# A change to a kernel

A Trainium2 kernel in Tile for eight cores. Each change is traced through the code before it is run; then its result is given, and at the end why.

## The inputs

From the reference program:

~~~python
D_MODEL = 2048
BATCH = 1
SEQ = 256
DEPTH = 1
HEAD_DIM = 128
A_HEADS = 12
DILATED_PATTERNS = ((128, 1), (512, 4), (2048, 16))
B_HEADS = 8
M_HEADS = 4
M_HEAD_DIM = 256
MEM_LEN = 256
A_WIDTH = A_HEADS * HEAD_DIM
B_WIDTH = B_HEADS * HEAD_DIM
M_WIDTH = M_HEADS * M_HEAD_DIM
N_BRANCH = 3
BLK = 128
REL_BUCKETS = 32
REL_MAX_DIST = 2048
EPS = 1e-6
IN_WIDTHS = (A_WIDTH, A_WIDTH, A_WIDTH, A_WIDTH,
             B_WIDTH, B_WIDTH, B_WIDTH, B_WIDTH, B_HEADS,
             M_WIDTH, M_WIDTH, N_BRANCH * D_MODEL)
IN_COLS = 4 * A_WIDTH + 4 * B_WIDTH + B_HEADS + 2 * M_WIDTH + N_BRANCH * D_MODEL
kernel_name = "hybrid_gated_dilated_fox_memory_block"
_drawn_inputs = setup_float32
def setup_float32(seed: int = 0) -> dict:
    key = jax.random.key(0)
    ks = jax.random.split(key, 20)
    f32 = jnp.float32
    def gain(k, shape):
        return 1.0 + 0.02 * jax.random.normal(k, shape, f32)
    return {
        "x": jax.random.normal(ks[0], (BATCH, SEQ, D_MODEL), f32),
        "mem": jax.random.normal(ks[1], (BATCH, MEM_LEN, D_MODEL), f32),
        "norm_g": gain(ks[2], (DEPTH, D_MODEL)),
        "mem_norm_g": gain(ks[3], (DEPTH, D_MODEL)),
        "w_in": jax.random.normal(ks[4], (DEPTH, D_MODEL, IN_COLS), f32) * D_MODEL ** -0.5,
        "b_forget": jnp.linspace(2.0, 6.0, B_HEADS, dtype=f32)[None]
                    + 0.1 * jax.random.normal(ks[5], (DEPTH, B_HEADS), f32),
        "b_gate": 0.02 * jax.random.normal(ks[6], (DEPTH, N_BRANCH, D_MODEL), f32),
        "rel_bias": 0.1 * jax.random.normal(ks[7], (REL_BUCKETS, A_HEADS), f32),
        "q_norm_a": gain(ks[8], (DEPTH, HEAD_DIM)),
        "k_norm_a": gain(ks[9], (DEPTH, HEAD_DIM)),
        "q_norm_b": gain(ks[10], (DEPTH, HEAD_DIM)),
        "k_norm_b": gain(ks[11], (DEPTH, HEAD_DIM)),
        "q_norm_m": gain(ks[12], (DEPTH, M_HEAD_DIM)),
        "k_norm_m": gain(ks[13], (DEPTH, M_HEAD_DIM)),
        "w_mem_kv": jax.random.normal(ks[14], (DEPTH, D_MODEL, 2 * M_WIDTH), f32) * D_MODEL ** -0.5,
        "w_proj_a": jax.random.normal(ks[15], (DEPTH, A_WIDTH, D_MODEL), f32) * A_WIDTH ** -0.5,
        "w_proj_b": jax.random.normal(ks[16], (DEPTH, B_WIDTH, D_MODEL), f32) * B_WIDTH ** -0.5,
        "w_proj_m": jax.random.normal(ks[17], (DEPTH, M_WIDTH, D_MODEL), f32) * M_WIDTH ** -0.5,
        "w_out": jax.random.normal(ks[18], (DEPTH, D_MODEL, D_MODEL), f32) * D_MODEL ** -0.5,
    }
def setup_float32(seed=0):
    import zlib
    import numpy as np
    out = dict(_drawn_inputs(seed))
    spreads = {}
    factors = {'norm_g': 8.0,
     'mem_norm_g': 8.0,
     'b_gate': 8.0,
     'rel_bias': 8.0,
     'q_norm_a': 8.0,
     'k_norm_a': 8.0,
     'q_norm_b': 8.0,
     'k_norm_b': 8.0,
     'q_norm_m': 8.0,
     'k_norm_m': 8.0}
    for name, (base, spread) in spreads.items():
        noise = np.random.default_rng([zlib.crc32(name.encode()), seed]).standard_normal(out[name].shape)
        drawn = base * np.exp(spread * noise) if base else spread * noise
        out[name] = __import__('jax').numpy.asarray(drawn.astype(out[name].dtype))
    for name, factor in factors.items():
        out[name] = (out[name] * factor).astype(out[name].dtype)
    return out
def setup_inputs():
    return {k: jnp.asarray(v).astype(jnp.bfloat16) for k, v in setup_float32(0).items()}
~~~

## The kernel

This version passes the check below. Parts that the changes do not touch are left out, as marked.

~~~python
import math
import numpy as np
import ml_dtypes
from concourse import bass, mybir
from concourse.masks import make_identity
from concourse.replica_groups import get_cc_xor_peer_info
BF = mybir.dt.bfloat16
HF = mybir.dt.float16
F32 = mybir.dt.float32
ALU = mybir.AluOpType
ACTF = mybir.ActivationFunctionType
AX = mybir.AxisListType
GROUPS = [list(range(8))]
NEG = -1.0e30
MASK = -60000.0
EPS = 1e-6
KT = 16
def input_shard_spec():
    return {}
def _bias_basis():
    d = 255 - np.arange(512)
    dc = np.maximum(d, 1).astype(np.float32)
# ... lines 23 to 34 left out
def kernel(tc, ins, outs):
# ... lines 36 to 42 left out
    def inline(name, arr):
        return nc.inline_tensor(arr.view(np.uint8), name=name).bitcast(BF)
    oh_d = inline("c_oh", _bias_basis())
    scr_t = nc.dram_tensor("scr_t", [128, 768], HF)
    scr_f = nc.dram_tensor("scr_f", [3, 384], HF)
    from contextlib import ExitStack
    PE, ACT, DVE, POOL, SP = (
# ... lines 50 to 55 left out
    with ExitStack() as es:
# ... lines 57 to 62 left out
        def new_acc():
            return acc.tile([128, 512], F32, name="acc", tag="acc")
        def new_acc_h():
            return acc.tile([128, 1024], HF, name="acch", tag="acc")
        def new_att_h():
            return att.tile([128, 1024], BF, name="atth", tag="att")
        def new_tp(dt):
            return tpp.tile([128, 512 if dt == F32 else 1024], dt, name="tp", tag="tp")
        def new_att():
            return att.tile([128, 512], F32, name="att", tag="att")
# ... lines 73 to 75 left out
        xs = pool.tile([128, 2, 2048], BF, name="xs")
        ms = pool.tile([32, 2048], BF, name="ms")
        msn = pool.tile([32, 2048], HF, name="msn")
        tri = pool.tile([128, 5, 128], BF, name="tri")
        xres = pool.tile([128, 2, 256], BF, name="xres")
        RING = 14
        PACE = 4
        FREE = 12
        SLOT = 2304
        flight = []
        st = dict(next=0, issued=0, used=0)
        def paced(inst):
            if len(flight) >= FREE + PACE:
                tc.add_manual_dep(
# ... lines 90 to 94 left out
            if st.get("after"):
                tc.add_manual_dep(
# ... lines 97 to 104 left out
        def ring(nk, n, parts, late=0):
            chunks.append((nk, n, parts, late))
        def plain(f):
            chunks.append(f)
        def load_x(c, eng=nc.sync):
            paced(eng.dma_start(out=xs[:, :, c * 512 : (c + 1) * 512], in_=xv[:, :, c * 512 : (c + 1) * 512]))
# ... lines 111 to 128 left out
        AK = ((0, 6), (6, 11), (11, 16))
# ... lines 130 to 134 left out
        GORD = (1, 0, 2)
# ... lines 136 to 142 left out
        def wcols(name, k0, k1):
            return lambda: ins[name][0].rearrange("(kt p) c -> p kt c", p=128)[:, k0:k1, bass.ds(pid * 256, 256)]
# ... lines 145 to 160 left out
        def want():
            st["used"] += 1
            prefetch()
            return loaded[st["used"] - 1]
        def prefetch():
            while st["next"] < len(chunks) and (st["issued"] < max(st["used"], 1) - 1 + RING or callable(chunks[st["next"]])):
# ... lines 167 to 172 left out
                tile = pool.tile([128, SLOT], BF, name="W", tag="W", bufs=RING)
# ... lines 174 to 176 left out
                    def load(o=o, w=w, f=f, v=v, cuts=cuts):
                        for k0, k1 in zip(cuts, cuts[1:]):
                            paced(nc.sync.dma_start(out=v[:, k0:k1, o : o + w], in_=f()[:, k0:k1, :]))
# ... lines 180 to 185 left out
        ident = pool.tile([128, 128], BF, name="ident")
        make_identity(nc, ident[:])
        sm = pool.tile([46, 128], BF, name="sm")
# ... lines 189 to 191 left out
        tab = pool.tile([34, 12], BF, name="tab")
        gp.memset(tab[:], 1.0)
        gp.dma_start(out=tab[0:32, :], in_=ins["rel_bias"][:, :])
        oh = pool.tile([34, 384], BF, name="oh")
        gp.dma_start(out=oh[:], in_=oh_d[:, bass.ds(128 - r * 128, 384)])
        bfb = pool.tile([128, 8], BF, name="bfb")
# ... lines 198 to 210 left out
        eF = pool.tile([128, 2, 2, 8, 128], BF, name="eF")
# ... lines 212 to 224 left out
        SC = 32.0
        eps_x = pool.tile([128, 1], F32, name="eps_x")
        nc.vector.memset(eps_x[:], EPS / SC / SC)
        eps_h = pool.tile([128, 1], F32, name="eps_h")
        nc.vector.memset(eps_h[:], EPS)
        warm = pool.tile([128, 512], BF, name="warm")
        nc.vector.memset(warm[:], 0.0)
        def rsqrt(name, ss, n, mul, eps):
            y = pool.tile([128, n], F32, name=f"rq_{name}")
            nc.scalar.activation(y[:], ss, ACTF.Ln, scale=mul, bias=eps[:])
            nc.scalar.activation(y[:], y[:], ACTF.Exp, scale=-0.5)
            return y
# ... lines 237 to 239 left out
        cols = pool.tile([128, 46], F32, name="cols")
        identh = pool.tile([128, 128], HF, name="identh")
        nc.vector.tensor_copy(identh[:], ident[:])
        ones = pool.tile([128, 1], HF, name="ones")
        nc.vector.memset(ones[:], 1.0)
        junk = pool.tile([128, 2048], BF, name="junk")
        xT = pool.tile([128, KT, 256], HF, name="xT")
        mT = pool.tile([128, 256, KT], HF, name="mT")
        mT1 = pool.tile([128, 32, KT], HF, name="mT1")
        def transposed(k0, n):
            ps = new_tp(BF)
            if k0 == 0:
                small = new_att_h()
                nc.tensor.transpose(small[:, 0:16], sm[0:16, :], ident[0:16, 0:16])
                nc.vector.tensor_scalar(cols[:, 0:16], small[:, 0:16], 1.0 / SC, None, ALU.mult)
            v = ps[:].rearrange("p (k t) -> p k t", k=4)
            for kk in range(n):
                for t in range(2):
# ... lines 258 to 261 left out
                    )
            w = 1 if k0 == 0 else 2
            for kk in range(0, n, w):
                k = k0 + kk
                g = cols[:, k : k + w].unsqueeze(2).to_broadcast([128, w, 256])
                nc.vector.tensor_tensor(xT[:, k : k + w, :], v[:, kk : kk + w], g, ALU.mult)
        G = {
            "a": pool.tile([128, 7, 384], HF, name="G_a"),
            "b": pool.tile([128, 7, 256], HF, name="G_b"),
            "m": pool.tile([128, 7, 256], HF, name="G_m"),
# ... lines 272 to 274 left out
        def evac(eng, dst, src, rs):
            if eng == "v":
                nc.vector.tensor_scalar(dst, src, rs, None, ALU.mult)
            else:
                nc.scalar.activation(dst, src, ACTF.Copy, scale=rs)
        def slot(nm, s):
            return G[nm][:, s, :]
        def exchange(nm):
            g = G[nm]
            with tc.collective(
                replica_groups=GROUPS, shared_outs=[g[:, 3:6, :]], sems=1, alternate_barrier_sems=True
            ) as cc:
                (recv,) = cc.sems
                for arm in tc.SwitchCoreId([mybir.EngineType.Pool], n=128):
                    peer = get_cc_xor_peer_info(arm.logical, 1, node_id_4=arm.node_id_4)
                    rr = arm.logical % 2
                    m = peer.peer_dma_mask
                    kw = dict(remote_sem=recv, pid=peer.peer_pid, routing_id=peer.peer_routing_id, dma_engine_mask=m)
                    cc.remote_dma(g[:, 3, :], g[:, 6 - 6 * rr, :], **kw)
                    cc.remote_dma(g[:, 4:6, :], g[:, 1:3, :], **kw)
                    cc.wait_inc(recv, 2 * m.bit_count(), acquire=[g[:, 3:6, :]])
        def broadcast(dst, src):
            with tc.collective(replica_groups=GROUPS, shared_outs=[dst], sems=1) as cc:
                inc = cc.remote_dma_broadcast_einops(dst, src, remote_sem=cc.sems[0], repeat="R p f -> S p R f")
                cc.wait_inc(cc.sems[0], inc, acquire=[dst])
        frow = pool.tile([3, 384], HF, name="frow")
        T_A = pool.tile([128, 3, 256], HF, name="T_A")
        def bias_a():
            psf = new_att()
            tabm = pool.tile([34, 3], BF, name="tabm")
            nc.vector.tensor_copy(tabm[:], tab[:, bass.ds(p * 3, 3)])
            nc.tensor.matmul(psf[0:3, 0:384], tabm[:], oh[:], start=True, stop=True)
            nc.vector.tensor_scalar(frow[:], psf[0:3, 0:384], MASK, None, ALU.max)
        aBF, aBS = new_acc(), new_acc()
        ssx = pool.tile([128, 2, 4], F32, name="ssx")
        def x_chunk(c):
            if c == 0:
                transposed(0, 2)
                transposed(2, 2)
            else:
                transposed(4 * c, 4)
            for t in range(2):
                nc.scalar.activation(
                    junk[:, 0:512], xs[:, t, c * 512 : c * 512 + 512], ACTF.Square, accum_out=ssx[:, t, c : c + 1]
                )
        def b_first(W, c):
            for kk in range(4):
                for jj in range(2):
                    nc.tensor.matmul(
                        aBF[:, jj * 256 : jj * 256 + 256],
                        W[:, kk, jj * 128 : jj * 128 + 128],
                        xT[:, c * 4 + kk, :],
                        start=c == 0 and kk == 0 and jj == 0,
                        stop=c == 3 and kk == 3 and jj == 1,
                    )
        def b_second(W, c):
            for kk in range(4):
                for t in range(2):
                    nc.tensor.matmul(
                        aBS[:, t * 256 : t * 256 + 256],
                        xT[:, c * 4 + kk, t * 128 : t * 128 + 128],
                        W[:, kk, 256:512],
                        start=c == 0 and kk == 0 and t == 0,
                        stop=c == 3 and kk == 3 and t == 1,
                    )
        rbc = pool.tile([128, 256], F32, name="rbc")
        def rows_of_rs():
            rs16 = pool.tile([128, 2], HF, name="rs16")
            nc.vector.tensor_copy(rs16[:], rs_x[:])
            ps = new_att()
            for t in range(2):
                nc.tensor.matmul(
                    ps[:, t * 128 : t * 128 + 128],
                    rs16[:, t : t + 1].to_broadcast([128, 128]),
                    identh[:],
                    start=t == 0,
                    stop=t == 1,
                )
            nc.vector.tensor_copy(rbc[:], ps[:, 0:256])
        def evac_T(nm, t, c0, src):
            m = src.shape[1]
            tk = slice(t * 128, t * 128 + 128)
            nc.vector.tensor_tensor(
                G[nm][:, slotF[t], c0 * 128 : (c0 + m) * 128].rearrange("p (c q) -> p c q", q=128),
                src[:, :, tk],
                rbc[:, tk].unsqueeze(1).to_broadcast([128, m, 128]),
                ALU.mult,
            )
        ssm = pool.tile([32, 1], F32, name="ssm")
        rsm = pool.tile([32, 1], F32, name="rsm")
        def mem_stats():
            nc.scalar.activation(junk[0:32, :], ms[:], ACTF.Square, accum_out=ssm[:])
            nc.scalar.activation(rsm[:], ssm[:], ACTF.Ln, scale=1.0 / 2048, bias=eps_h[0:32, :])
            nc.scalar.activation(rsm[:], rsm[:], ACTF.Exp, scale=-0.5)
        def mem_transpose():
            ps = new_tp(HF)
            for kt in range(KT):
                nc.tensor.transpose(
                    ps[:, kt * 32 : kt * 32 + 32], msn[:, kt * 128 : kt * 128 + 128], identh[0:32, 0:32]
                )
            nc.vector.tensor_tensor(
                mT1[:].rearrange("p t k -> p k t"),
                ps[:, 0:512].rearrange("p (k t) -> p k t", k=KT),
                cols[:, 16:32].unsqueeze(2).to_broadcast([128, KT, 32]),
                ALU.mult,
            )
        prefetch()
        x_chunk(0)
        W = want()
# ... lines 384 to 387 left out
        W = want()
# ... lines 389 to 391 left out
        W = want()
        b_first(W, 2)
        b_second(W, 2)
        ssx2 = pool.tile([128, 2], F32, name="ssx2")
        nc.vector.tensor_reduce(ssx2[:], ssx[:], AX.X, ALU.add)
        rs_x = rsqrt("x", ssx2[:], 2, 1.0 / 2048 / SC / SC, eps_x)
        mem_stats()
        bias_a()
        W = want()
        b_first(W, 3)
        rows_of_rs()
        b_second(W, 3)
        for t in range(2):
            evac_T("b", t, 0, aBF[:].rearrange("p (c t) -> p c t", c=2))
            evac("s", slot("b", slotS[t]), aBS[:, t * 256 : t * 256 + 256], rs_x[:, t : t + 1])
        nc.vector.tensor_scalar(msn[:], ms[:], rsm[:], None, ALU.mult)
        exchange("b")
        gp.dma_start(out=scr_f[:, :], in_=frow[:])
        def small_vectors():
            pst = new_tp(BF)
            nc.tensor.transpose(pst[:, 0:46], sm[:, :], ident[0:46, 0:46])
            nc.vector.tensor_scalar(cols[:, 16:32], pst[:, 16:32], 1.0 / SC, None, ALU.mult)
            nc.vector.tensor_copy(cols[:, 32:46], pst[:, 32:46])
            for i, (a, b, s) in enumerate(((32, 33, 128), (34, 35, 128), (36, 38, 256), (37, 39, 256))):
                nc.vector.scalar_tensor_tensor(
                    gqk[:, i : i + 1], cols[:, a : a + 1], 1.0 / math.sqrt(s), cols[:, b : b + 1], ALU.mult, ALU.mult
                )
            nc.vector.tensor_scalar(bgh[:], cols[:, 40:46], 0.5, None, ALU.mult)
        gqk = pool.tile([128, 4], F32, name="gqk")
        bgh = pool.tile([128, 6], F32, name="bgh")
        lfe = pool.tile([128, 8, 16], HF, name="lfe")
        T_B = pool.tile([128, 2, 256], F32, name="T_B")
        def bias_b():
            lfm = pool.tile([128, 2, 2], HF, name="lfm")
            lfe0 = lfe[:, 0, :].rearrange("p (t h) -> p t h", t=2)
            nc.vector.tensor_copy(lfm[:], lfe0[:, :, bass.ds(p * 2, 2)])
            mk = tri[:].rearrange("p b c -> p (b c)")[:, bass.ds(384 - r * 128, 256)]
            psc = new_att()
            for i in range(2):
                for t in range(2):
                    nc.tensor.matmul(
                        psc[:, i * 256 + t * 128 : i * 256 + 256],
                        lfm[:, t, i : i + 1].to_broadcast([128, 128]),
                        tri[:, 0 : 2 - t, :],
                        start=t == 0,
                        stop=t == 1,
                    )
            nc.vector.tensor_tensor(
                T_B[:],
                mk.unsqueeze(1).to_broadcast([128, 2, 256]),
                psc[:].rearrange("p (h k) -> p h k", h=2),
                ALU.subtract,
            )
        everyO = {
            "a": pool.tile([128, 8, 3, 128], BF, name="eO_a"),
            "b": pool.tile([128, 8, 2, 128], BF, name="eO_b"),
            "m": pool.tile([128, 8, 2, 128], BF, name="eO_m"),
        }
        sent = {}
        coll = {}
        def send(dst, src, i):
            return coll["cc"].remote_dma_broadcast_einops(
                dst, src, remote_sem=coll["cc"].sems[i], repeat="R p f -> S p R f"
            )
        def attention(nm):
            g = G[nm]
            nch = 3 if nm == "a" else 2
            n = nch * 128
            nh = 1 if nm == "m" else nch
            dh = n // nh
            dk = dh // 128
            sq = pool.tile([128, 3 * n], HF, name="sq", tag="sq")
            gf = g[:, bass.ds(r * 3, 3), :].rearrange("p s n -> p (s n)")
            gz = g[:, bass.ds(r * 3 + 3, 1), :].squeeze(1)
            sqs = 1.0 / 64
            ss = pool.tile([128, 3 * nh], F32, name=f"ssh_{nm}")
            for i in range(3 * nh):
                sl = slice(i * dh, i * dh + dh)
                if i < nh:
                    nc.scalar.activation(sq[:, sl], gf[:, sl], ACTF.Square, scale=sqs, accum_out=ss[:, i : i + 1])
                else:
                    nc.vector.tensor_tensor_reduce(
                        sq[:, sl], gf[:, sl], gf[:, sl], sqs * sqs, 0.0, ALU.mult, ALU.add, ss[:, i : i + 1]
                    )
            V = pool.tile([128, 2, n], HF, name=f"V_{nm}")
            nc.vector.tensor_copy(V[:], g[:, bass.ds(4 - r * 3, 2), :])
            yield
            rs = rsqrt(nm, ss[:], 3 * nh, 1.0 / dh / sqs / sqs, eps_h)
            yield
            kn = pool.tile([128, 3, n], HF, name=f"kn_{nm}")
            knf = kn[:].rearrange("p s n -> p (s n)")
            for i in range(3 * nh):
                sl = slice(i * dh, i * dh + dh)
                nc.vector.tensor_scalar(knf[:, sl], gf[:, sl], rs[:, i : i + 1], None, ALU.mult)
            yield
            gi = {"a": 0, "b": 1, "m": 2}[nm]
            qT = pool.tile([128, nch, 128], HF, name=f"qT_{nm}")
            kT = pool.tile([128, nch, 256], HF, name=f"kT_{nm}")
            ps = new_acc_h() if nm == "m" else new_tp(HF)
            for c in range(nch):
                nc.tensor.transpose(ps[:, c * 128 : c * 128 + 128], kn[:, 0, c * 128 : c * 128 + 128], identh[:])
            if nm == "m":
                for c in range(2):
                    nc.vector.tensor_scalar(
                        qT[:, c, :], ps[:, c * 128 : c * 128 + 128], gqk[:, gi + c : gi + c + 1], None, ALU.mult
                    )
            else:
                nc.vector.tensor_scalar(
                    qT[:].rearrange("p c q -> p (c q)"), ps[:, 0:n], gqk[:, gi : gi + 1], None, ALU.mult
                )
            ps = new_acc_h() if nm == "m" else new_tp(HF)
            for c in range(nch):
                for t in range(2):
                    nc.tensor.transpose(
                        ps[:, c * 256 + t * 128 : c * 256 + t * 128 + 128],
                        kn[:, 1 + t, c * 128 : c * 128 + 128],
                        identh[:],
                    )
            nc.scalar.copy(kT[:].rearrange("p c q -> p (c q)"), ps[:, 0 : 2 * n])
            yield
            th = pool.tile([128, n], F32, name="th", tag="th", bufs=2)
            nc.vector.tensor_scalar(th[:], gz, -80.0, None, ALU.max)
            nc.scalar.activation(th[:], th[:], ACTF.Exp, scale=-1.0)
            nc.scalar.activation(th[:], th[:], ACTF.Ln, bias=1.0)
            nc.scalar.activation(th[:], th[:], ACTF.Exp, scale=-1.0)
            yield
            P = pool.tile([128, nh * 256], HF, name=f"P_{nm}")
            den = pool.tile([128, nh], F32, name=f"den_{nm}")
            mx = pool.tile([128, nh], F32, name=f"mx_{nm}")
            srcs = []
            for h0 in range(0, nh, 2):
                hs = list(range(h0, min(h0 + 2, nh)))
                m = len(hs)
                S = new_att()
                for i, h in enumerate(hs):
                    if nm == "a":
                        nc.tensor.matmul(
                            S[:, i * 256 : i * 256 + 256], flip[:], T_A[:, h, :], start=True, stop=False
                        )
                    for c in range(dk):
                        nc.tensor.matmul(
                            S[:, i * 256 : i * 256 + 256],
                            qT[:, h * dk + c, :],
                            kT[:, h * dk + c, :],
                            start=c == 0 and nm != "a",
                            stop=c == dk - 1,
# ... lines 538 to 540 left out
                if nm == "b":
                    src = pool.tile([128, 512], F32, name="sb")
                    sv = src[:].rearrange("p (h k) -> p h k", h=2)
                    nc.vector.tensor_tensor(sv, Sv, T_B[:], ALU.add)
                    Sv = sv
                nc.vector.tensor_reduce(mx[:, h0 : h0 + m], Sv, AX.X, ALU.max, negate=True)
                srcs.append((hs, src))
            yield
            for hs, src in srcs:
                for i, h in enumerate(hs):
                    nc.scalar.activation(
                        P[:, h * 256 : h * 256 + 256],
                        src[:, i * 256 : i * 256 + 256],
                        ACTF.Exp,
                        bias=mx[:, h : h + 1],
                        accum_out=den[:, h : h + 1],
                    )
            yield
            ps = new_tp(HF)
            for i in range(2 * nh):
                nc.tensor.transpose(ps[:, i * 128 : i * 128 + 128], P[:, i * 128 : i * 128 + 128], identh[:])
            PT = pool.tile([128, nh * 256], HF, name=f"PT_{nm}")
            if nh < 3:
                nc.vector.tensor_copy(PT[:], ps[:, 0 : nh * 256])
            else:
                nc.vector.tensor_copy(PT[:, 0:256], ps[:, 0:256])
                nc.scalar.copy(PT[:, 256 : nh * 256], ps[:, 256 : nh * 256])
            rd = pool.tile([128, nh], F32, name=f"rd_{nm}")
            nc.vector.reciprocal(rd[:], den[:])
            sz = pool.tile([128, n], F32, name=f"sz_{nm}")
            nc.vector.tensor_tensor(sz[:], th[:], gz, ALU.mult)
            yield
            O = new_att()
            for h in range(nh):
# ... lines 575 to 582 left out
            og = pool.tile([128, n], BF, name=f"og_{nm}")
            for h in range(nh):
                sl = slice(h * dh, h * dh + dh)
                nc.vector.scalar_tensor_tensor(og[:, sl], O[:, sl], rd[:, h : h + 1], sz[:, sl], ALU.mult, ALU.mult)
            yield
            ps = new_tp(BF)
            for c in range(nch):
                nc.tensor.transpose(ps[:, c * 128 : c * 128 + 128], og[:, c * 128 : c * 128 + 128], ident[:])
            oT = pool.tile([128, n], BF, name=f"oT_{nm}")
            done = nc.vector.tensor_copy(oT[:], ps[:, 0:n])
            if nm == "m":
                st["after"] = done
# ... lines 595 to 597 left out
            if nm == "b":
                broadcast(dst, oT[:])
            else:
                sent[nm] = send(dst, oT[:], "am".index(nm))
            yield
        def attention_t(nm):
            g = G[nm]
            nh = 3 if nm == "a" else 2
            n = nh * 128
            gi = "ab".index(nm)
            gq = g[:, bass.ds(r * 3, 1), :].squeeze(1)
            gk = g[:, bass.ds(r * 3 + 1, 2), :].rearrange("p s n -> p (s n)")
            gz = g[:, bass.ds(r * 3 + 3, 1), :].squeeze(1)
            sqs = 1.0 / 64
            sq = pool.tile([128, 3 * n], HF, name="sq", tag="sq")
            nc.scalar.activation(sq[:, 0:n], gq, ACTF.Square, scale=sqs)
            ssk = pool.tile([128, 2 * nh], F32, name=f"ssk_{nm}")
            for i in range(2 * nh):
                sl = slice(i * 128, i * 128 + 128)
                o = sq[:, n + i * 128 : n + i * 128 + 128]
                if i < nh // 2:
                    nc.scalar.activation(o, gk[:, sl], ACTF.Square, scale=sqs, accum_out=ssk[:, i : i + 1])
                else:
                    nc.vector.tensor_tensor_reduce(
                        o, gk[:, sl], gk[:, sl], sqs * sqs, 0.0, ALU.mult, ALU.add, ssk[:, i : i + 1]
                    )
            V = pool.tile([128, 2, n], HF, name=f"V_{nm}")
            qT = pool.tile([128, n], HF, name=f"qT_{nm}")
            yield
            rsk = rsqrt(f"k{nm}", ssk[:], 2 * nh, 1.0 / 128 / sqs / sqs, eps_h)
            ssq = new_tp(F32)
            for h in range(nh):
                nc.tensor.matmul(ssq[:, h : h + 1], sq[:, h * 128 : h * 128 + 128], ones[:], start=h == 0, stop=h == nh - 1)
            yield
            kn = pool.tile([128, 2, n], HF, name=f"kn_{nm}")
            knf = kn[:].rearrange("p s n -> p (s n)")
            for i in range(2 * nh):
                sl = slice(i * 128, i * 128 + 128)
                nc.vector.tensor_scalar(knf[:, sl], gk[:, sl], rsk[:, i : i + 1], None, ALU.mult)
            rsq = rsqrt(f"q{nm}", ssq[:, 0:nh], nh, 1.0 / 128 / sqs / sqs, eps_h)
            yield
            nc.vector.tensor_scalar(qT[:], gq, gqk[:, gi : gi + 1], None, ALU.mult)
            kT = pool.tile([128, nh, 256], HF, name=f"kT_{nm}")
            ps = new_tp(HF)
            for c in range(nh):
                for t in range(2):
                    nc.tensor.transpose(
                        ps[:, c * 256 + t * 128 : c * 256 + t * 128 + 128],
                        kn[:, t, c * 128 : c * 128 + 128],
                        identh[:],
                    )
            nc.scalar.copy(kT[:].rearrange("p c q -> p (c q)"), ps[:, 0 : 2 * n])
            nc.vector.tensor_copy(V[:], g[:, bass.ds(4 - r * 3, 2), :])
            yield
            th = pool.tile([128, n], F32, name="th", tag="th", bufs=2)
            nc.vector.tensor_scalar(th[:], gz, -80.0, None, ALU.max)
            nc.scalar.activation(th[:], th[:], ACTF.Exp, scale=-1.0)
            nc.scalar.activation(th[:], th[:], ACTF.Ln, bias=1.0)
            nc.scalar.activation(th[:], th[:], ACTF.Exp, scale=-1.0)
            yield
            P = pool.tile([128, n * 2], HF, name=f"P_{nm}")
            den = pool.tile([128, nh], F32, name=f"den_{nm}")
            mx = pool.tile([128, nh], F32, name=f"mx_{nm}")
            L = pool.tile([128, nh, 256], F32, name=f"L_{nm}")
            T = T_A if nm == "a" else T_B
            for h0 in range(0, nh, 2):
                h1 = min(h0 + 2, nh)
                S = new_att()
                for h in range(h0, h1):
                    o = (h - h0) * 256
                    nc.tensor.matmul(S[:, o : o + 256], qT[:, h * 128 : h * 128 + 128], kT[:, h, :], start=True, stop=True)
                for h in range(h0, h1):
                    o = (h - h0) * 256
                    nc.vector.scalar_tensor_tensor(
                        L[:, h, :], S[:, o : o + 256], rsq[:, h : h + 1], T[:, h, :], ALU.mult, ALU.add
                    )
                    nc.vector.tensor_reduce(mx[:, h : h + 1], L[:, h, :], AX.X, ALU.max, negate=True)
            yield
            rd = pool.tile([128, nh], F32, name=f"rd_{nm}")
            for h in range(nh):
                sl = slice(h * 256, h * 256 + 256)
                nc.scalar.activation(
                    P[:, sl], L[:, h, :], ACTF.Exp, bias=mx[:, h : h + 1], accum_out=den[:, h : h + 1]
                )
                nc.vector.reciprocal(rd[:, h : h + 1], den[:, h : h + 1])
                nc.vector.tensor_scalar(P[:, sl], P[:, sl], rd[:, h : h + 1], None, ALU.mult)
            yield
            ps = new_tp(HF)
            for i in range(2 * nh):
                nc.tensor.transpose(ps[:, i * 128 : i * 128 + 128], P[:, i * 128 : i * 128 + 128], identh[:])
            PT = pool.tile([128, nh * 256], HF, name=f"PT_{nm}")
            nc.vector.tensor_copy(PT[:, 0:512], ps[:, 0:512])
            if nh == 3:
                nc.scalar.copy(PT[:, 512:], ps[:, 512 : nh * 256])
            sz = pool.tile([128, n], F32, name=f"sz_{nm}")
            nc.vector.tensor_tensor(sz[:], th[:], gz, ALU.mult)
            yield
            O = new_att()
            for h in range(nh):
                for t in range(2):
                    nc.tensor.matmul(
                        O[:, h * 128 : h * 128 + 128],
                        V[:, t, h * 128 : h * 128 + 128],
                        PT[:, h * 256 + t * 128 : h * 256 + t * 128 + 128],
                        start=t == 0,
                        stop=t == 1,
                    )
            oT = pool.tile([128, n], BF, name=f"oT_{nm}")
            nc.vector.tensor_tensor(oT[:], O[:, 0:n], sz[:], ALU.mult)
            dst = everyO[nm][:].rearrange("p r c q -> p r (c q)")
            if nm == "b":
                broadcast(dst, oT[:])
            else:
                sent[nm] = send(dst, oT[:], 0)
            yield
        def proj_a(s):
            aA = [new_acc() for _ in range(2)]
            for k0, k1 in AK:
                W = want()
                for kt in range(k0, k1):
                    if s == 0:
                        for jj in range(3):
# ... lines 720 to 725 left out
                            )
                    else:
                        for t in range(2):
                            nc.tensor.matmul(
# ... lines 730 to 735 left out
                    if kt % 2 and kt != KT - 1:
                        yield
            if s == 0:
                for t in range(2):
                    evac_T("a", t, 0, aA[0][:].rearrange("p (c t) -> p c t", c=2))
                    evac_T("a", t, 2, aA[1][:, 0:256].unsqueeze(1))
                yield
                return
            for t in range(2):
                evac("vs"[t], slot("a", slotS[t]), aA[t][:, 0:384], rs_x[:, t : t + 1])
            yield
        def proj_kv():
            aK = [new_acc() for _ in range(2)]
            for h in range(2):
                W = want()
                for kk in range(8):
# ... lines 752 to 760 left out
                    if kk == 3:
                        yield
                if h == 0:
                    yield
            for t in range(2):
                evac("s", slot("m", slotS[t]), aK[t][:, 0:256], SC)
            exchange("m")
            yield
        gth = pool.tile([128, 3, 2, 256], BF, name="gth")
        gss = {}
        def gates():
            for b in GORD:
                pg = new_acc()
                for h in range(2):
                    W = want()
                    for q in range(2):
# ... lines 777 to 786 left out
                        if not (h == 1 and q == 1):
                            yield
                gs = pool.tile([128, 2, 256], F32, name=f"gs{b}")
                gss[b] = gs
                nc.vector.tensor_tensor(
                    gs[:],
                    pg[:].rearrange("p (j t) -> p j t", j=2),
                    rbc[:].unsqueeze(1).to_broadcast([128, 2, 256]),
                    ALU.mult,
                )
                yield
        def gate_tanh(b):
            for jj in range(2):
                nc.scalar.activation(
                    gth[:, b, jj, :], gss[b][:, jj, :], ACTF.Tanh, scale=0.5, bias=bgh[:, 2 * b + jj : 2 * b + jj + 1]
                )
        aM = [new_acc() for _ in range(2)]
        for h in range(2):
            W = want()
# ... lines 806 to 818 left out
        at = {"b": attention_t("b"), "a": attention_t("a"), "m": attention("m")}
        next(at["b"])
        next(at["b"])
        ff = pool.tile([128, 2, 8], F32, name="ff")
        for t in range(2):
            nc.vector.scalar_tensor_tensor(
                ff[:, t, :], aM[t][:, 0:8], rs_x[:, t : t + 1], bfb[:], ALU.mult, ALU.add
            )
        fa = pool.tile([128, 2, 8], F32, name="fa")
        nc.vector.scalar_tensor_tensor(fa[:], ff[:], -1.0, ff[:], ALU.mult, ALU.max)
        next(at["b"])
        nc.scalar.activation(fa[:], fa[:], ACTF.Exp, scale=-1.0)
        nc.scalar.activation(fa[:], fa[:], ACTF.Ln, bias=1.0)
        for t in range(2):
            evac("s", slot("m", slotF[t]), aM[t][:, 8:264], rs_x[:, t : t + 1])
        lfb = pool.tile([128, 2, 8], HF, name="lfb")
        nc.vector.scalar_tensor_tensor(lfb[:], ff[:], 0.0, fa[:], ALU.min, ALU.subtract)
        dmT = mT[:].rearrange("p (r t) k -> p r (t k)", r=8)
        with tc.collective(replica_groups=GROUPS, shared_outs=[lfe[:], dmT], sems=2) as cc:
# ... lines 838 to 843 left out
            for i, d in enumerate((lfe[:], dmT)):
                cc.wait_inc(cc.sems[i], inc[i], acquire=[d])
        gp.dma_start(
            out=bass.AP(scr_t, 127 * 768, [[256, 3], [-768, 128], [1, 256]]),
            in_=bass.AP(scr_f, 0, [[384, 3], [1, 128], [1, 256]]),
        )
        gp.dma_start(out=T_A[:], in_=scr_t[:, :].rearrange("q (h k) -> q h k", h=3))
        def step(g):
            next(g, None)
        for u in range(2):
            gp.tensor_copy(xres[:, :, u * 128 : u * 128 + 128], xs[:, :, bass.ds(pid * 128 + u * 1024, 128)])
        fa0, fa1 = proj_a(0), proj_a(1)
        kv = proj_kv()
        gt = gates()
        def play(score):
            for o in score.split():
                if o in "bam":
                    step(at[o])
                elif o[0] == "t":
                    gate_tanh(int(o[1]))
                else:
                    {"0": lambda: step(fa0), "1": lambda: step(fa1), "k": lambda: step(kv), "g": lambda: step(gt),
                     "B": bias_b, "X": lambda: exchange("a")}[o]()
        play("0 0 b b 0 0 0 B b 0 0 b 0 1 1 b 1 1 b 1 1 1 1 X")
        play("k k a k k a g a g g g m a a g m a m a g g m a m g m m g")
        with tc.collective(
            replica_groups=GROUPS, shared_outs=[everyO["a"][:], everyO["m"][:]], sems=2
        ) as coll["cc"]:
            play("m a g m g m g")
            for i, nm in enumerate("am"):
                coll["cc"].wait_inc(coll["cc"].sems[i], sent[nm], acquire=[everyO[nm][:]])
        W_p = {"b": [want()], "a": [want(), want()], "m": [want()]}
        W_o = [want(), want()]
        eM0 = pool.tile([128, 8, 256], BF, name="eM0")
        eM1 = [pool.tile([128, 8, 128], BF, name=f"eM1{jj}") for jj in range(2)]
        mgT = pool.tile([128, 2, 2, 128], BF, name="mgT")
        def project(nm, t, jj, pu, o):
            nch = 3 if nm == "a" else 2
            for k in range(4 * nch):
                w = W_p[nm][k // 6] if nm == "a" else W_p[nm][0]
                nc.tensor.matmul(
                    pu[:, o : o + 128],
                    w[:, k % 6 if nm == "a" else k, jj * 128 : jj * 128 + 128],
                    everyO[nm][:, 2 * (k // nch) + t, k % nch, :],
                    start=k == 0,
                    stop=k == 4 * nch - 1,
                )
        part = pool.tile([128, 2, 2, 128], F32, name="part")
        def gated(nm, t, j0, j1, pu):
            d = pool.tile([128, j1 - j0, 128], F32, name=f"mp_{nm}{t}{j0}")
            nc.vector.scalar_tensor_tensor(
                d[:],
                gth[:, "abm".index(nm), j0:j1, t * 128 : t * 128 + 128],
                1.0,
                pu[:, 0 : (j1 - j0) * 128].rearrange("p (j q) -> p j q", q=128),
                ALU.add,
                ALU.mult,
            )
            return d
        def branch_b(t):
            pu = new_acc()
            for jj in range(2):
                project("b", t, jj, pu, jj * 128)
            nc.vector.scalar_tensor_tensor(
                part[:, :, t],
                gth[:, 1, :, t * 128 : t * 128 + 128],
                1.0,
                pu[:, 0:256].rearrange("p (j q) -> p j q", j=2),
                ALU.add,
                ALU.mult,
            )
        def branch_a(t):
            pu = new_acc()
            for jj in range(2):
                project("a", t, jj, pu, jj * 128)
            d = gated("a", t, 0, 2, pu)
            nc.vector.tensor_tensor(part[:, :, t], part[:, :, t], d[:], ALU.add)
        def branch_m(t, j0, j1):
            pu = new_acc() if t == 0 else new_tp(F32)
            for jj in range(j0, j1):
                project("m", t, jj, pu, (jj - j0) * 128)
            d = gated("m", t, j0, j1, pu)
            nc.vector.tensor_tensor(mgT[:, t, j0:j1], part[:, j0:j1, t], d[:], ALU.add)
        play("t1 t0 t2")
        for g in (gt, at["a"], at["m"]):
            for _ in g:
                pass
        dsts = [eM0[:], eM1[0][:], eM1[1][:]]
        PIECES = ((0, 0), (0, 1), (1, 0), (1, 1))
        fin = pool.tile([128, 2, 256], BF, name="fin")
        def out_proj(t, u):
            po = new_att()
            ks = [(c, jj) for jj in range(2) for c in range(8)]
            for i, (c, jj) in enumerate(ks):
                lhs = eM0[:, c, jj * 128 : jj * 128 + 128] if t == 0 else eM1[jj][:, c, :]
                k = c * 2 + jj
                nc.tensor.matmul(
# ... lines 941 to 945 left out
                )
            sl = slice(u * 128, u * 128 + 128)
            nc.vector.scalar_tensor_tensor(fin[:, t, sl], po[:, 0:128], 0.5, xres[:, t, sl], ALU.mult, ALU.add)
            nc.vector.tensor_copy(eF[:, t, u, 0, :], fin[:, t, sl])
        with tc.collective(
            replica_groups=GROUPS, shared_outs=dsts + [eF[:, :, :, 1:, :]], sems=7, alternate_barrier_sems=True
        ) as cc:
            incs = []
# ... lines 954 to 970 left out
            for arm in tc.SwitchCoreId([mybir.EngineType.Pool], n=128):
                rr = arm.logical % 8
                if rr:
                    peer = get_cc_xor_peer_info(arm.logical, rr, node_id_4=arm.node_id_4)
                    for i, (t, u) in enumerate(PIECES):
# ... lines 976 to 982 left out
                        )
                else:
                    n = sum(
                        get_cc_xor_peer_info(arm.logical + q, q, node_id_4=arm.node_id_4).peer_dma_mask.bit_count()
# ... lines 987 to 997 left out
~~~

## The check

Each version is built for the chip and then run in the instruction-level simulator with its race detector on. The run must end, and the outputs must be finite and agree with the reference within bounds. A version can fail by a data race, a semaphore race, a deadlock, NaN or inf, wrong values, a read of memory that it has not written, or a refusal by the build. The simulator fills memory that was never written with NaN and refuses most reads of bytes that still belong to an earlier tile. Tile gives a tile its slot at its first write; tiles of one tag take their slots in the order in which the code first writes them, while other ready work may be reordered; a deadlock over slots is found when the kernel is built.

## Change 1, to the kernel above

~~~diff
--- before.py
+++ after.py
@@ -420,7 +420,7 @@
         gqk = pool.tile([128, 4], F32, name="gqk")
         bgh = pool.tile([128, 6], F32, name="bgh")
         lfe = pool.tile([128, 8, 16], HF, name="lfe")
-        T_B = pool.tile([128, 2, 256], F32, name="T_B")
+        bias = {}
         def bias_b():
             lfm = pool.tile([128, 2, 2], HF, name="lfm")
             lfe0 = lfe[:, 0, :].rearrange("p (t h) -> p t h", t=2)
@@ -436,12 +436,15 @@
                         start=t == 0,
                         stop=t == 1,
                     )
-            nc.vector.tensor_tensor(
-                T_B[:],
-                mk.unsqueeze(1).to_broadcast([128, 2, 256]),
-                psc[:].rearrange("p (h k) -> p h k", h=2),
-                ALU.subtract,
-            )
+            for h in range(2):
+                nc.vector.scalar_tensor_tensor(
+                    bias["T"][:, h, :],
+                    psc[:, h * 256 : h * 256 + 256],
+                    bias["nirq"][:, h : h + 1],
+                    mk,
+                    ALU.mult,
+                    ALU.add,
+                )
         everyO = {
             "a": pool.tile([128, 8, 3, 128], BF, name="eO_a"),
             "b": pool.tile([128, 8, 2, 128], BF, name="eO_b"),
@@ -621,6 +624,12 @@
                     nc.vector.tensor_tensor_reduce(
                         o, gk[:, sl], gk[:, sl], sqs * sqs, 0.0, ALU.mult, ALU.add, ssk[:, i : i + 1]
                     )
+            th = pool.tile([128, n], F32, name="th", tag="th", bufs=2)
+            def silu():
+                nc.vector.tensor_scalar(th[:], gz, -80.0, None, ALU.max)
+                nc.scalar.activation(th[:], th[:], ACTF.Exp, scale=-1.0)
+                nc.scalar.activation(th[:], th[:], ACTF.Ln, bias=1.0)
+                nc.scalar.activation(th[:], th[:], ACTF.Exp, scale=-1.0)
             V = pool.tile([128, 2, n], HF, name=f"V_{nm}")
             qT = pool.tile([128, n], HF, name=f"qT_{nm}")
             yield
@@ -634,9 +643,21 @@
             for i in range(2 * nh):
                 sl = slice(i * 128, i * 128 + 128)
                 nc.vector.tensor_scalar(knf[:, sl], gk[:, sl], rsk[:, i : i + 1], None, ALU.mult)
-            rsq = rsqrt(f"q{nm}", ssq[:, 0:nh], nh, 1.0 / 128 / sqs / sqs, eps_h)
-            yield
+            nrq = rsqrt(f"q{nm}", ssq[:, 0:nh], nh, 1.0 / 128 / sqs / sqs, eps_h)
+            irq = pool.tile([128, nh], F32, name=f"irq_{nm}")
+            nc.vector.reciprocal(irq[:], nrq[:])
+            nc.vector.tensor_scalar(nrq[:], nrq[:], -1.0, None, ALU.mult)
             nc.vector.tensor_scalar(qT[:], gq, gqk[:, gi : gi + 1], None, ALU.mult)
+            T = pool.tile([128, nh, 256], F32, name=f"T_{nm}")
+            if nm == "a":
+                silu()
+                for h in range(nh):
+                    nc.vector.tensor_scalar(T[:, h, :], T_A[:, h, :], irq[:, h : h + 1], None, ALU.mult)
+            else:
+                nirq = pool.tile([128, nh], F32, name=f"nirq_{nm}")
+                nc.vector.tensor_scalar(nirq[:], irq[:], -1.0, None, ALU.mult)
+                bias["T"], bias["nirq"] = T, nirq
+            yield
             kT = pool.tile([128, nh, 256], HF, name=f"kT_{nm}")
             ps = new_tp(HF)
             for c in range(nh):
@@ -646,20 +667,19 @@
                         kn[:, t, c * 128 : c * 128 + 128],
                         identh[:],
                     )
-            nc.scalar.copy(kT[:].rearrange("p c q -> p (c q)"), ps[:, 0 : 2 * n])
+            kTf = kT[:].rearrange("p c q -> p (c q)")
+            nc.scalar.copy(kTf[:, 0:512], ps[:, 0:512])
+            if nh == 3:
+                nc.vector.tensor_copy(kTf[:, 512:], ps[:, 512 : 2 * n])
             nc.vector.tensor_copy(V[:], g[:, bass.ds(4 - r * 3, 2), :])
             yield
-            th = pool.tile([128, n], F32, name="th", tag="th", bufs=2)
-            nc.vector.tensor_scalar(th[:], gz, -80.0, None, ALU.max)
-            nc.scalar.activation(th[:], th[:], ACTF.Exp, scale=-1.0)
-            nc.scalar.activation(th[:], th[:], ACTF.Ln, bias=1.0)
-            nc.scalar.activation(th[:], th[:], ACTF.Exp, scale=-1.0)
-            yield
+            if nm == "b":
+                silu()
+                yield
             P = pool.tile([128, n * 2], HF, name=f"P_{nm}")
             den = pool.tile([128, nh], F32, name=f"den_{nm}")
             mx = pool.tile([128, nh], F32, name=f"mx_{nm}")
             L = pool.tile([128, nh, 256], F32, name=f"L_{nm}")
-            T = T_A if nm == "a" else T_B
             for h0 in range(0, nh, 2):
                 h1 = min(h0 + 2, nh)
                 S = new_att()
@@ -668,16 +688,22 @@
                     nc.tensor.matmul(S[:, o : o + 256], qT[:, h * 128 : h * 128 + 128], kT[:, h, :], start=True, stop=True)
                 for h in range(h0, h1):
                     o = (h - h0) * 256
-                    nc.vector.scalar_tensor_tensor(
-                        L[:, h, :], S[:, o : o + 256], rsq[:, h : h + 1], T[:, h, :], ALU.mult, ALU.add
-                    )
-                    nc.vector.tensor_reduce(mx[:, h : h + 1], L[:, h, :], AX.X, ALU.max, negate=True)
+                    nc.vector.tensor_tensor_reduce(
+                        L[:, h, :],
+                        S[:, o : o + 256],
+                        T[:, h, :],
+                        nrq[:, h : h + 1],
+                        3.0e38,
+                        ALU.add,
+                        ALU.min,
+                        mx[:, h : h + 1],
+                    )
             yield
             rd = pool.tile([128, nh], F32, name=f"rd_{nm}")
             for h in range(nh):
                 sl = slice(h * 256, h * 256 + 256)
                 nc.scalar.activation(
-                    P[:, sl], L[:, h, :], ACTF.Exp, bias=mx[:, h : h + 1], accum_out=den[:, h : h + 1]
+                    P[:, sl], L[:, h, :], ACTF.Exp, scale=-1.0, bias=mx[:, h : h + 1], accum_out=den[:, h : h + 1]
                 )
                 nc.vector.reciprocal(rd[:, h : h + 1], den[:, h : h + 1])
                 nc.vector.tensor_scalar(P[:, sl], P[:, sl], rd[:, h : h + 1], None, ALU.mult)
@@ -865,11 +891,11 @@
                     {"0": lambda: step(fa0), "1": lambda: step(fa1), "k": lambda: step(kv), "g": lambda: step(gt),
                      "B": bias_b, "X": lambda: exchange("a")}[o]()
         play("0 0 b b 0 0 0 B b 0 0 b 0 1 1 b 1 1 b 1 1 1 1 X")
-        play("k k a k k a g a g g g m a a g m a m a g g m a m g m m g")
+        play("k k a k k g g a g a g a g a m g a m g a m g")
         with tc.collective(
             replica_groups=GROUPS, shared_outs=[everyO["a"][:], everyO["m"][:]], sems=2
         ) as coll["cc"]:
-            play("m a g m g m g")
+            play("a m g m m g m g m g m m")
             for i, nm in enumerate("am"):
                 coll["cc"].wait_inc(coll["cc"].sems[i], sent[nm], acquire=[everyO[nm][:]])
         W_p = {"b": [want()], "a": [want(), want()], "m": [want()]}
~~~

### Trace

1. The diff, in order.
 - Tile `T_B` [128,2,256] F32 goes, and a dict `bias` comes.
 - `bias_b` writes `bias["T"]` with two `scalar_tensor_tensor` from the `psc` bank, scalar `bias["nirq"]`, in1 `mk`.
 - In `attention_t`, `th` (tag "th", bufs 2) is named in segment 1 and written inside `silu()`.
 - Segment 3 gains `irq`, the negation of `nrq`, `qT`, tile `T_{nm}` [128,nh,256] F32, and `nirq` for b.
 - The kT copy is split between ACT and DVE. The old th block goes, and only b keeps a separate silu segment.
 - Scores use `tensor_tensor_reduce` with scale `nrq`, op1 min. Exp gets `scale=-1.0`.
 - Both later scores are rewritten.

2. Is `bias["T"]` set before `B` runs? Three `next(at["b"])` precede the scores. The third runs segment 3, ending in `bias["T"], bias["nirq"] = T, nirq`. The first score plays b b (kT, silu), then `B`, then b (scores). Writer, then reader: closed. Six b's plus three make nine, and b has nine segments.

3. Counts for the others. a now has eight segments: seven a's in the second score, the eighth inside the collective. That eighth holds `sent[nm] = send(dst, oT[:], 0)`, when `coll["cc"]` exists. m has ten: three, then seven in the collective, so its `send` is inside too. k has four, all before the first m, so `exchange("m")` precedes m's reads. g has 4 x 3 = 12: eight plus four. The `want()` order (proj_a, kv, gates, W_p) is unaltered.

4. Slots of shared tags. First writes of "th" run b (segment 5), a (segment 3, later in the score), m. With two slots m waits for b's last read, `sz`, long before. In "acc", pg1, pg0, m's two halves and pg2 keep their order, and pg0 now ends at g8, before m's fourth segment. `ssq` is written in segment 2 and read in 3, with only g between for a. In "att", a's O precedes m's S. No cycle appears in the printed lines.

5. The arithmetic. For b, T = mk - psc/rq, and L = (S + T)(-rq) = -(rq S - psc + rq mk). The mask is scaled by a positive rq. For a, T = T_A/rq, giving L = -(rq S + T_A). A min from 3.0e38 gives -max, and Exp of `-L + mx` is the old exponent. `irq` reads `nrq` before `nc.vector.tensor_scalar(nrq[:], nrq[:], -1.0, ...)`, an overlap Tile orders. MASK -60000 over an rq near 1/8 stays finite in F32. The values close.

6. Operands. `S` and `psc` are the single PSUM tensor input of their instruction; T and `mk` are SBUF. `nrq[:, h : h + 1]` is a [P,1] scalar, which the Trainium skill's VectorE page allows in general; it does not say whether this builder method takes one as scale. For kT, `ps` columns 0:512 go to ACT and 512:768 to DVE, in one bank. The PSUM page makes simultaneous reads by two engines a collision, but Tile's bank tracker serializes that pair. `gqk` is now read one segment earlier; the call of `small_vectors` is in a left-out line and is not guessed at.

7. Does the new memory fit? `T_b` replaces `T_B` (2048 each). `T_a` is new: 3 x 256 x 4 = 3072 bytes per partition. `irq_a`, `irq_b` and `nirq_b` pad to 32 each: growth 3168. Nothing of that size is dropped: `T_A` [128,3,256] HF stays alive as source. The Trainium skill's SBUF page gives about 208 KiB usable, 212992 bytes, so the total is worth adding up.

8. The old total, in bytes per partition.
 - W 14 x 4608 = 64512; xs 8192, ms 4096, msn 4096, tri 1280, xres 1024: 83200.
 - ident, sm 512; oh 768; eF 8192; warm 1024; cols 192; identh 256; junk 4096: 98240.
 - xT 8192, mT 8192, mT1 1024, G 5376 + 3584 + 3584: 128192.
 - frow 768, T_A 1536, rbc 1024, T_B 2048, everyO 14336, sq 2304: 150208.
 - Attention m 7168 (V, kn, qT, kT, P, PT, sz, og, oT); b 9216 and a 13824 (V, qT, kn, kT, P, L, PT, sz, oT): 180416.
 - th 3072, gth 3072, gs 6144, eM0 4096, eM1 4096, mgT 1024, part 2048: 203968.
 - mp tiles 4096 if the m calls cover all four halves; fin 1024: 209088.
 - Small tiles at 32-byte padding, lfe's 256 among them: about 1440, giving 210528.

9. Does that agree with a kernel that passes? It leaves 2464 bytes, less than a fifteenth ring slot of 4608, so `RING = 14` fits this limit. After the change: 210528 + 3168 = 213696, which is 704 over 212992. Left-out tiles can only add.

10. Could sharing save it? Only "sq", "th" and "W" share a tag among the large SBUF tiles; the attention tiles carry names with `nm`, hence separate slots. If names did not separate tags, the sum would be far smaller; and a smaller DMA scratch, set in a line left out, would raise the limit. Those are the two doubts. `T_a` cannot share one slot with `L_a`: both are live in the score segment under different names.

11. Weighing. Order, counts, values and reads before write all close. The remaining fault is space: one F32 tile of 3072 bytes beside the kept `T_A`, against about 2.4 KiB of room. It would be met at the build, before any run. The forecast is a refusal for lack of SBUF, with doubt because the margin is under 1 KiB and the pool's opening line is left out.

Verdict before the run: the build refuses it (chance of passing: 35 in 100).

### Result

The version was refused by the build.

~~~text
ValueError: Not enough space for pool "sbuf" with 208.6875 kb per partition, max_allocated=0 in MemoryType.SB. There was 207.8740234375 kb per partition left
Pool allocated at kernel.py:73
~~~

## Trying a fix

Steps 7 to 9 found this. The message's 208.6875 kb is the pool's need, exactly 213696 bytes; the 207.8740234375 kb left are 212863. `T_a` overfills the pool by 833 bytes. `L_b` is dead before `L_a`, so one shared slot supplies more than that.

~~~diff
--- before.py
+++ after.py
@@ -680,5 +680,5 @@
             den = pool.tile([128, nh], F32, name=f"den_{nm}")
             mx = pool.tile([128, nh], F32, name=f"mx_{nm}")
-            L = pool.tile([128, nh, 256], F32, name=f"L_{nm}")
+            L = pool.tile([128, nh, 256], F32, name=f"L_{nm}", tag="L")
             for h0 in range(0, nh, 2):
                 h1 = min(h0 + 2, nh)
~~~

One slot of 3072 bytes replaces 2048 plus 3072, so the need falls to 211648, which is 1215 below the limit. The first write of `L_a` now waits for the Exp reads of `L_b`; all b segments end in the first score and depend on nothing of a's scores, so no slot cycle follows. Values are untouched. The remaining risk is a fault hidden until now, such as the `[P, 1]` scale of `tensor_tensor_reduce` or the reordered scores. Chance of passing: 80 in 100.

The patched version passed the check.

The run confirms that the need now fits and that the new scores and the `[P, 1]` scale of `tensor_tensor_reduce` pass the check; the patched version was not run on a chip. The patch cures the fault for the check. It gives up separate buffers: the first write of `L_a` waits for the last Exp read of `L_b`. Another such place is `kn_{nm}` in `attention_t`: `kn_b` is last read before `kn_a` is first written, and one slot of 1536 bytes in place of 1024 plus 1536 would save 1024, more than the 833 missing; no run tested it.

## Why change 1 failed

The rule comes from the message: a pool's whole need per partition must fit what is left, and every name that has no shared `tag` adds its own slot. Before the change the need was 210528 bytes, 3168 less than after it, and 2335 were to spare. `T_A` served as the bias of a directly, so no second copy in F32 was needed.

On a chip. The build refuses this version, so no program exists and nothing reaches a chip.

The trace in hindsight. The forecast was right, and steps 7 to 9 decided it: the new total of 213696, which is 210528 plus the growth of 3168, equals the message's request exactly.

False figures are in steps 7, 9 and 11, all from the limit. Step 7 takes "212992 bytes" as usable; 212863 were left. Step 8's sum of 210528 holds, but step 9's "leaves 2464 bytes" should be 2335, and its "704 over 212992" should be 833 over 212863. Step 11's "about 2.4 KiB of room" was about 2.28 KiB.

The count of mp tiles in step 8 rested partly on left-out lines, and the message's total agrees with it. The result settles step 10's doubts: names do separate the slots, and no larger limit was set. The scale operand of `tensor_tensor_reduce` in step 6 is not settled by this message, but the patched version keeps that operand and passed the check.

To carry over. When a change adds tiles under names of their own and frees less than it adds, in a kernel near the SBUF limit, add up the pool in bytes per partition by name and tag, and keep a margin for a limit slightly below the nominal 208 KiB.
